# Seven-product block multiply extended to one FFN gate block and the mixer's gate-A projection, with that projection moved ahead of the SGU sections and the surrounding work re-timed

A Trainium2 kernel in Tile, reviewed for correctness before it was run.

## The reference

~~~python
import jax, jax.numpy as jnp
from jax import lax
import numpy as np
D_MODEL = 1024
BATCH = 1
SEQ = 256
DEPTH = 1
CHUNK = 64
Q_BLOCK = 128
FOX_HEAD_DIM = 128
N_FOX_HEADS = D_MODEL // FOX_HEAD_DIM
FOX_WIDTH = N_FOX_HEADS * FOX_HEAD_DIM
SGU_GROUP_DIM = 128
N_SGU_GROUPS = D_MODEL // SGU_GROUP_DIM
SGU_WIDTH = N_SGU_GROUPS * SGU_GROUP_DIM
SGU_LEN = 128
D_FF = 4 * D_MODEL
RMS_EPS = 1e-6
LN_EPS = 1e-5
COL_Q = 0
COL_K = COL_Q + FOX_WIDTH
COL_V = COL_K + FOX_WIDTH
COL_F = COL_V + FOX_WIDTH
COL_U = COL_F + N_FOX_HEADS
COL_SV = COL_U + SGU_WIDTH
COL_GA = COL_SV + SGU_WIDTH
COL_GB = COL_GA + D_MODEL
IN_WIDTH = COL_GB + D_MODEL
kernel_name = "fox_gmlp_gated_macaron_block"
def rmsnorm(x, g):
    xf = x.astype(jnp.float32)
    y = xf * lax.rsqrt(jnp.mean(xf * xf, axis=-1, keepdims=True) + RMS_EPS)
    return (y * g.astype(jnp.float32)).astype(x.dtype)
def swiglu(h, w_gate, w_up, w_down):
    return (jax.nn.silu(h @ w_gate) * (h @ w_up)) @ w_down
def forgetting_attention(q, k, v, f_logit, b_forget):
    B, S, H, D = q.shape
    nb = S // Q_BLOCK
    scale = 1.0 / np.sqrt(D).astype(np.float32)
    log_f = jax.nn.log_sigmoid(f_logit.astype(jnp.float32) + b_forget.astype(jnp.float32))
    c = jnp.cumsum(log_f, axis=1).transpose(0, 2, 1)
    kh = k.transpose(0, 2, 1, 3)
    vh = v.transpose(0, 2, 1, 3)
    qb = q.transpose(0, 2, 1, 3).reshape(B, H, nb, Q_BLOCK, D).transpose(2, 0, 1, 3, 4)
    cb = c.reshape(B, H, nb, Q_BLOCK).transpose(2, 0, 1, 3)
    k_pos = jnp.arange(S)
    def block(args):
        q_blk, c_blk, idx = args
        s = jnp.einsum('bhqd,bhkd->bhqk', q_blk, kh).astype(jnp.float32) * scale
        s = s + c_blk[..., :, None] - c[:, :, None, :]
        q_pos = idx * Q_BLOCK + jnp.arange(Q_BLOCK)
        s = jnp.where(k_pos[None, :] <= q_pos[:, None], s, -jnp.inf)
        p = jax.nn.softmax(s, axis=-1).astype(vh.dtype)
        return jnp.einsum('bhqk,bhkd->bhqd', p, vh)
    out = lax.map(block, (qb, cb, jnp.arange(nb)))
    return out.transpose(1, 0, 3, 2, 4).reshape(B, S, H * D)
def spatial_gating(u, v, ln_g, ln_b, w_s, b_s):
    B, S, W = v.shape
    G, C, L = N_SGU_GROUPS, SGU_GROUP_DIM, SGU_LEN
    vf = v.astype(jnp.float32).reshape(B, S, G, C)
    mu = jnp.mean(vf, axis=-1, keepdims=True)
    var = jnp.mean(jnp.square(vf - mu), axis=-1, keepdims=True)
    vn = ((vf - mu) * lax.rsqrt(var + LN_EPS)).reshape(B, S, W)
    vn = (vn * ln_g.astype(jnp.float32) + ln_b.astype(jnp.float32)).reshape(B, S // L, L, G, C)
    pos = jnp.arange(L)
    mask = (pos[None, :] // CHUNK) <= (pos[:, None] // CHUNK)
    w = jnp.where(mask[None], w_s.astype(jnp.float32), 0.0)
    mixed = jnp.einsum('gts,bnsgc->bntgc', w, vn) + b_s.astype(jnp.float32).T[None, None, :, :, None]
    return u * mixed.reshape(B, S, W).astype(u.dtype)
def setup_inputs(seed: int = 0) -> dict:
    key = jax.random.key(seed)
    ks = jax.random.split(key, 24)
    L, D, F = DEPTH, D_MODEL, D_FF
    nrm = lambda k, shape, fan_in: jax.random.normal(k, shape, jnp.float32) * (fan_in ** -0.5)
    gain = lambda k, shape: 1.0 + 0.05 * jax.random.normal(k, shape, jnp.float32)
    return {
        "x": jax.random.normal(ks[0], (BATCH, SEQ, D), jnp.float32),
        "ffn1_pre_g": gain(ks[1], (L, D)),
        "ffn1_w_gate": nrm(ks[2], (L, D, F), D),
        "ffn1_w_up": nrm(ks[3], (L, D, F), D),
        "ffn1_w_down": nrm(ks[4], (L, F, D), F),
        "ffn1_post_g": gain(ks[5], (L, D)),
        "mix_pre_g": gain(ks[6], (L, D)),
        "w_in": nrm(ks[7], (L, D, IN_WIDTH), D),
        "b_forget": jax.random.uniform(ks[8], (L, N_FOX_HEADS), jnp.float32, 2.0, 6.0),
        "sgu_ln_g": gain(ks[9], (L, SGU_WIDTH)),
        "sgu_ln_b": 0.02 * jax.random.normal(ks[10], (L, SGU_WIDTH), jnp.float32),
        "sgu_w_s": nrm(ks[11], (L, N_SGU_GROUPS, SGU_LEN, SGU_LEN), SGU_LEN),
        "sgu_b_s": 1.0 + 0.02 * jax.random.normal(ks[12], (L, N_SGU_GROUPS, SGU_LEN), jnp.float32),
        "w_out": nrm(ks[13], (L, D, D), D),
        "mix_post_g": gain(ks[14], (L, D)),
        "ffn2_pre_g": gain(ks[15], (L, D)),
        "ffn2_w_gate": nrm(ks[16], (L, D, F), D),
        "ffn2_w_up": nrm(ks[17], (L, D, F), D),
        "ffn2_w_down": nrm(ks[18], (L, F, D), F),
        "ffn2_post_g": gain(ks[19], (L, D)),
    }
def reference(x, ffn1_pre_g, ffn1_w_gate, ffn1_w_up, ffn1_w_down, ffn1_post_g,
              mix_pre_g, w_in, b_forget, sgu_ln_g, sgu_ln_b, sgu_w_s, sgu_b_s,
              w_out, mix_post_g, ffn2_pre_g, ffn2_w_gate, ffn2_w_up, ffn2_w_down,
              ffn2_post_g):
    B, S, D = x.shape
    H, HD = N_FOX_HEADS, FOX_HEAD_DIM
    for l in range(DEPTH):
        h = rmsnorm(x, ffn1_pre_g[l])
        x = x + 0.5 * rmsnorm(swiglu(h, ffn1_w_gate[l], ffn1_w_up[l], ffn1_w_down[l]), ffn1_post_g[l])
        h = rmsnorm(x, mix_pre_g[l])
        z = h @ w_in[l]
        q = z[..., COL_Q:COL_K].reshape(B, S, H, HD)
        k = z[..., COL_K:COL_V].reshape(B, S, H, HD)
        v = z[..., COL_V:COL_F].reshape(B, S, H, HD)
        f_logit = z[..., COL_F:COL_U]
        u_s = jax.nn.gelu(z[..., COL_U:COL_SV], approximate=False)
        v_s = jax.nn.gelu(z[..., COL_SV:COL_GA], approximate=False)
        gate_a = jax.nn.sigmoid(z[..., COL_GA:COL_GB])
        gate_b = jax.nn.sigmoid(z[..., COL_GB:IN_WIDTH])
        o_a = forgetting_attention(q, k, v, f_logit, b_forget[l])
        o_b = spatial_gating(u_s, v_s, sgu_ln_g[l], sgu_ln_b[l], sgu_w_s[l], sgu_b_s[l])
        merged = gate_a * o_a + gate_b * o_b
        x = x + rmsnorm(merged @ w_out[l], mix_post_g[l])
        h = rmsnorm(x, ffn2_pre_g[l])
        x = x + 0.5 * rmsnorm(swiglu(h, ffn2_w_gate[l], ffn2_w_up[l], ffn2_w_down[l]), ffn2_post_g[l])
    return x
_drawn_inputs = setup_inputs
def setup_inputs(seed=0):
    import zlib
    import numpy as np
    out = dict(_drawn_inputs(seed))
    spreads = {}
    factors = {'sgu_ln_g': 2.715, 'sgu_ln_b': 6.899, 'sgu_b_s': 5.957, 'ffn2_post_g': 3.609}
    for name, (base, spread) in spreads.items():
        noise = np.random.default_rng([zlib.crc32(name.encode()), seed]).standard_normal(out[name].shape)
        drawn = base * np.exp(spread * noise) if base else spread * noise
        out[name] = __import__('jax').numpy.asarray(drawn.astype(out[name].dtype))
    for name, factor in factors.items():
        out[name] = (out[name] * factor).astype(out[name].dtype)
    return out
~~~

## The kernel before

This version passed the check below.

~~~python
from contextlib import ExitStack
import numpy as np
import concourse.bass as bass
import concourse.tile as tile
from concourse import mybir
from concourse._compat import with_exitstack
F32 = mybir.dt.float32
F32R = mybir.dt.float32r
AF = mybir.ActivationFunctionType
ALU = mybir.AluOpType
AX = mybir.AxisListType
PSUM = bass.MemoryType.PSUM
P = 128
D = 1024
T = 256
NT = T // P
FF = 4096
NF = FF // P
KT = D // P
H = 8
HD = 128
RMS_EPS = 1e-6
LN_EPS = 1e-5
SCALE = 1.0 / float(np.sqrt(np.float32(HD)))
NB = 4
KEEP = 1
HOLD = 2
WARM = 14
FORGET, SCORES, TURN = 5, 3, 3
FAST1 = {(b, "u") for b in range(1, NB)}
FAST2 = {(b, "u") for b in range(1, NB)}
FASTM = set()
@with_exitstack
def block(ctx: ExitStack, tc: tile.TileContext, a: dict, out: bass.AP):
    nc = tc.nc
    const = ctx.enter_context(tc.tile_pool(name="const", bufs=1))
    raws = ctx.enter_context(tc.tile_pool(name="raws", bufs=5))
    wts = ctx.enter_context(tc.tile_pool(name="wts", bufs=4))
    gains = ctx.enter_context(tc.tile_pool(name="gains", bufs=2))
    mid = ctx.enter_context(tc.tile_pool(name="mid", bufs=10))
    big = ctx.enter_context(tc.tile_pool(name="big", bufs=3))
    part = ctx.enter_context(tc.tile_pool(name="part", bufs=1))
    aux = ctx.enter_context(tc.tile_pool(name="aux", bufs=1))
    small = ctx.enter_context(tc.tile_pool(name="small", bufs=4))
    psum = ctx.enter_context(tc.tile_pool(name="psum", bufs=8, space=PSUM))
    def bank(name):
        return psum.tile([P, 512], F32, tag="ps", name=name)
    def mid_tile(shape, name):
        return mid.tile(shape, F32, tag="m", name=name)
    const.tile([P, 96], F32, name="pad0")
    x = const.tile([P, NT, D], F32, name="x")
    nc.sync.dma_start(out=x[:, 0, :], in_=a["x"][0])
    xT = const.tile([P, KT, NT, 2, P], F32R, name="xT")
    ident = const.tile([P, P], F32, name="ident")
    nc.sync.dma_start(out=ident, in_=a["ident"])
    power = const.tile([P, 4], F32, name="power")
    const.tile([P, 32], F32, name="pad1")
    nc.vector.memset(power, -0.5)
    def gain(name, by=D):
        g = gains.tile([P, D], F32, tag="g", name=f"g_{name}")
        for c in range(0, D, by):
            nc.sync.dma_start(out=g[:, c:c + by], in_=a[name][:, c:c + by])
        return g
    def split(hi, lo, src):
        return [nc.scalar.copy(out=hi, in_=src),
                nc.vector.tensor_tensor(out=lo, in0=src, in1=hi.bitcast(F32), op=ALU.subtract)]
    def in_order(instructions):
        last = {}
        for i in instructions:
            if i.ins.engine in last:
                tc.add_manual_dep(i.ins, last[i.ins.engine], mybir.DependencyInfo(
                    mybir.DependencyClass.NoSync, mybir.DependencyReason.DATA), reason="in_order")
            last[i.ins.engine] = i.ins.name
    def load(src, name, parts=1):
        raw = raws.tile([P, 2048], F32, tag="raw", name=f"raw_{name}")
        for c in range(0, 2048, 2048 // parts):
            cs = slice(c, c + 2048 // parts)
            nc.sync.dma_start(out=raw[:, cs], in_=src[:, cs])
        return raw
    def parts_of(raw, name, parts=1, trace=None):
        hi = wts.tile([P, 2048], F32R, tag="hi", name=f"hi_{name}")
        lo = wts.tile([P, 2048], F32R, tag="lo", name=f"lo_{name}")
        for c in range(0, 2048, 2048 // parts):
            cs = slice(c, c + 2048 // parts)
            done = split(hi[:, cs], lo[:, cs], raw[:, cs])
            if trace is not None:
                trace.append(done)
        return hi, lo
    def quarter(src, name, parts=1):
        return parts_of(load(src, name), name, parts)
    pending = []
    def later(n, fn):
        pending.append([n, fn])
    def tick():
        now = [e for e in pending if e[0] <= 1]
        pending[:] = [e for e in pending if e[0] > 1]
        for e in pending:
            e[0] -= 1
        for e in now:
            e[1]()
    def square_sum(srcs, name, trace=None, shared=True):
        ms = small.tile([P, 2], F32, tag="ms", name=f"ms_{name}")
        for c, src in enumerate(srcs):
            if shared and c == 1:
                junk = mid_tile([P, 512], f"junk_{name}{c}")
                done = nc.vector.scalar_tensor_tensor(out=junk, in0=src, scalar=1.0 / D, in1=src, op0=ALU.mult,
                                                      op1=ALU.mult, accum_out=ms[:, c:c + 1])
                if trace is not None:
                    trace.append(done)
                continue
            junk = small.tile([P, 512], mybir.dt.bfloat16, tag="junk", name=f"junk_{name}{c}", bufs=1)
            nc.scalar.activation(out=junk, in_=src, func=AF.Square, scale=1.0 / 32.0, accum_out=ms[:, c:c + 1])
        return ms
    def rstd(ms, name, trace=None):
        r = small.tile([P, 1], F32, tag="r", name=f"r_{name}")
        done = [nc.vector.tensor_scalar(out=r, in0=ms[:, 0:1], scalar1=ms[:, 1:2], scalar2=RMS_EPS, op0=ALU.add,
                                        op1=ALU.add),
                nc.gpsimd.tensor_tensor(out=r, in0=r, in1=power[:, 0:1], op=ALU.pow)]
        if trace is not None:
            trace.extend(done)
        return r
    def halves(v):
        return [v[:, c * 512:(c + 1) * 512] for c in range(2)]
    def to_xT(t, c, src, name):
        ps = bank(f"tp_{name}{t}{c}")
        for i in range(4):
            nc.tensor.transpose(out=ps[:, i * P:(i + 1) * P], in_=src[:, i * P:(i + 1) * P], identity=ident)
        dst = xT[:, c * 4:c * 4 + 4, t]
        return split(dst[:, :, 0, :], dst[:, :, 1, :], ps.rearrange("p (k c) -> p k c", c=P))
    def normed(t, c, r, g, name):
        hn = mid_tile([P, 512], f"hn_{name}{t}{c}")
        return hn, nc.vector.scalar_tensor_tensor(out=hn, in0=halves(x[:, t])[c], scalar=r, in1=g[c], op0=ALU.mult,
                                                  op1=ALU.mult)
    def pre_norm(t, g, name):
        r = rstd(square_sum(halves(x[:, t]), f"{name}{t}"), f"{name}{t}")
        hs = [normed(t, c, r, halves(g), name)[0] for c in range(2)]
        def go():
            for c in range(2):
                to_xT(t, c, hs[c], name)
        return go
    def post_norm(t, ys, g, half, name):
        ms = square_sum(ys, f"{name}{t}", shared=False)
        ygs = []
        for c in range(2):
            yg = mid_tile([P, 512], f"yg_{name}{t}{c}")
            nc.vector.scalar_tensor_tensor(out=yg, in0=ys[c], scalar=half, in1=halves(g)[c], op0=ALU.mult, op1=ALU.mult)
            ygs.append(yg)
        r = rstd(ms, f"{name}{t}")
        for xc, yg in zip(halves(x[:, t]), ygs):
            nc.vector.scalar_tensor_tensor(out=xc, in0=yg, scalar=r, in1=xc, op0=ALU.mult, op1=ALU.add)
    def wide(ps, lhs):
        top = ps.rearrange("p (t a c) -> p t a c", a=2, c=P)[:, :, 0, :]
        for k in range(KT):
            hi, lo = lhs(k)
            nc.tensor.matmul(ps, lhsT=hi, rhs=xT[:, k], start=k == 0, stop=False, skip_group_check=True)
            nc.tensor.matmul(top, lhsT=lo, rhs=xT[:, k, :, 0, :], start=False, stop=k == KT - 1, skip_group_check=True)
    def wide_sum(ps, name, scale=1.0):
        pv = ps.rearrange("p (t a c) -> p t a c", a=2, c=P)
        n = pv.shape[1]
        low = mid_tile([P, n, P], f"low_{name}")
        nc.scalar.activation(out=low, in_=pv[:, :, 1, :], func=AF.Copy, scale=scale)
        s = mid_tile([P, n, P], f"s_{name}")
        if scale == 1.0:
            nc.vector.tensor_tensor(out=s, in0=pv[:, :, 0, :], in1=low, op=ALU.add)
        else:
            nc.vector.scalar_tensor_tensor(out=s, in0=pv[:, :, 0, :], scalar=scale, in1=low, op0=ALU.mult, op1=ALU.add)
        return s
    def proj(ps, t, w, kh, i, n):
        for k in range(i * 4 // n, (i + 1) * 4 // n):
            hi, lo = [v[:, k * 512:(k + 1) * 512] for v in w]
            for q, (xs, v) in enumerate(((0, hi), (0, lo), (1, hi))):
                nc.tensor.matmul(ps, lhsT=xT[:, kh * 4 + k, t, xs, :], rhs=v, start=kh == 0 and k == 0 and q == 0,
                                 stop=kh == 1 and k == 3 and q == 2)
    def section(src, name, done, first=None, within=None):
        for c in range(2):
            pss = [bank(f"{name}{t}{c}") for t in range(NT)]
            for kh in range(2):
                early = first and (c, kh) == (0, 0)
                w = first[kh] if first and c == 0 else quarter(src[c, kh], f"{name}{c}{kh}")
                for i in range(2):
                    if early:
                        for j in range(2):
                            if (i, j) == (1, 1):
                                within()
                            proj(pss[i], i, w, kh, j, 2)
                    else:
                        for t in range(NT):
                            proj(pss[t], t, w, kh, i, 2)
                    if kh == 1 and i == 1:
                        for t in range(NT):
                            done(t, c, pss[t])
                    yield
    def section_by_tile(src, name, done, parts=1):
        ws = {}
        for t in range(NT):
            for c in range(2):
                for kh in range(2):
                    if (c, kh) not in ws:
                        ws[c, kh] = quarter(src[c, kh], f"{name}{c}{kh}", parts)
                ps = bank(f"{name}{t}{c}")
                for kh in range(2):
                    proj(ps, t, ws[c, kh], kh, 0, 1)
                    if kh == 1:
                        done(t, c, ps)
                    yield
    def sums(name):
        kept = big.tile([P, NT, 2, 512], F32, tag="b", name=f"kept_{name}")
        for t in range(NT):
            for c in range(2):
                hi, lo = [xT[:, c * 4:c * 4 + 4, t, i, :].bitcast(F32) for i in range(2)]
                nc.vector.tensor_tensor(out=kept[:, t, c].rearrange("p (k c) -> p k c", c=P), in0=hi, in1=lo, op=ALU.add)
        a11, a12, a21, a22 = [kept[:, i, j] for i in range(2) for j in range(2)]
        parts = part.tile([P, 4, 4, 2, P], F32R, tag="p", name=f"parts_{name}")
        v = []
        for i, (p, q, op) in enumerate(((a21, a22, ALU.subtract), (0, a11, ALU.subtract), (a11, a21, ALU.subtract),
                                        (a12, 1, ALU.add))):
            p, q = [v[z] if isinstance(z, int) else z for z in (p, q)]
            v.append(mid_tile([P, 512], f"sum_{name}{i}"))
            nc.vector.tensor_tensor(out=v[i], in0=p, in1=q, op=op)
            split(parts[:, i, :, 0, :], parts[:, i, :, 1, :], v[i].rearrange("p (k c) -> p k c", c=P))
        return parts
    def fast(src, name, parts, done):
        def get(c, kh):
            return load(src[c, kh], f"{name}{c}{kh}")
        def lhs_x(kh, t):
            return lambda k, xs: xT[:, kh * 4 + k, t, xs, :]
        def lhs_s(i):
            return lambda k, xs: parts[0][:, i, k, xs, :]
        def product(ps, lhs, raw, nm, start):
            w = parts_of(raw, f"{name}{nm}")
            for k in range(4):
                hi, lo = [z[:, k * 512:(k + 1) * 512] for z in w]
                for q, (xs, z) in enumerate(((0, hi), (0, lo), (1, hi))):
                    nc.tensor.matmul(ps, lhsT=lhs(k, xs), rhs=z, start=start and k == 0 and q == 0,
                                     stop=k == 3 and q == 2, skip_group_check=True)
        def add(out, p, q):
            nc.vector.tensor_tensor(out=out, in0=p, in1=q, op=ALU.add)
        def more(raw, c, kh):
            nc.gpsimd.dma_start(out=raw, in_=src[c, kh], accum_op=ALU.add)
        def mixed(nm, p, q, op):
            o = mid_tile([P, 512], f"{name}{nm}")
            nc.vector.tensor_tensor(out=o, in0=p, in1=q, op=op)
            return o
        b11 = get(0, 0)
        a = bank(f"{name}A")
        product(a, lhs_x(0, 0), b11, "p1", True)
        p1 = mid_tile([P, 512], f"{name}p1")
        nc.scalar.copy(out=p1, in_=a)
        yield
        t1 = get(1, 0)
        more(t1, 0, 0)
        c = bank(f"{name}C")
        product(c, lhs_s(0), t1, "p5", True)
        yield
        b22 = get(1, 1)
        add(b11, t1, b22)
        b = bank(f"{name}B")
        product(b, lhs_s(1), b11, "p6", True)
        u2 = mixed("u2", b, p1, ALU.add)
        w = mixed("w", c, u2, ALU.subtract)
        yield
        b21 = get(0, 1)
        product(a, lhs_x(1, 0), b21, "p2", False)
        done(0, 0, a)
        yield
        t3 = get(1, 0)
        more(t3, 1, 1)
        d = bank(f"{name}D")
        product(d, lhs_s(2), t3, "p7", True)
        done(1, 1, mixed("y11", w, d, ALU.subtract))
        yield
        product(c, lhs_s(3), b22, "p3", False)
        done(0, 1, mixed("y01", c, u2, ALU.subtract))
        yield
        add(b11, b11, b21)
        product(d, lhs_x(1, 1), b11, "p4", False)
        done(1, 0, mixed("y10", d, u2, ALU.add))
        yield
    marks = {}
    def ffn(n, quick, done, before=None, after=None, first=None, within=None):
        gs, us, dn = a[f"g{n}"], a[f"u{n}"], a[f"dn{n}"]
        hTs, ys, downs, sgs = {}, {}, {}, {}
        def down(f, t, cs=(0, 1)):
            if f not in downs:
                w = quarter(dn[f // 2], f"d{n}_{f}")
                for i in range(2):
                    downs[f + i] = [v[:, i * 1024:(i + 1) * 1024] for v in w]
            if t not in ys:
                ys[t] = [bank(f"y{n}_{t}{c}") for c in range(2)]
            hi, lo = downs[f]
            for q, (xs, w) in enumerate(((0, hi), (0, lo), (1, hi))):
                for c in cs:
                    nc.tensor.matmul(ys[t][c], lhsT=hTs[f // 4][:, f % 4, t, xs, :], rhs=w[:, c * 512:(c + 1) * 512],
                                     start=f == 0 and q == 0, stop=f == NF - 1 and q == 2)
        def gate_done(b):
            def go(t, c, y):
                sg = mid_tile([P, 512], f"sg{n}_{b}{t}{c}")
                nc.scalar.activation(out=sg, in_=y, func=AF.Silu)
                sgs[t, c] = sg
            return go
        def up_done(b):
            def go(t, c, y):
                h = sgs[t, c]
                nc.vector.tensor_tensor(out=h, in0=y, in1=h, op=ALU.mult)
                def turn():
                    f4 = 2 * b + c
                    if f4 not in hTs:
                        hTs[f4] = big.tile([P, 4, NT, 2, P], F32R, tag="b", name=f"hT{n}_{f4}")
                    ps = bank(f"hp{n}_{b}{t}{c}")
                    for i in range(4):
                        nc.tensor.transpose(out=ps[:, i * P:(i + 1) * P], in_=h[:, i * P:(i + 1) * P], identity=ident)
                    marks[n, f4] = split(hTs[f4][:, :, t, 0, :], hTs[f4][:, :, t, 1, :],
                                         ps.rearrange("p (i c) -> p i c", c=P))[1]
                later(2, turn)
            return go
        side, parts = [], []
        for b in range(NB):
            steps = []
            for src, kind, fn in ((gs[b], "g", gate_done(b)), (us[b], "u", up_done(b))):
                nm = f"{kind}{n}_{b}"
                if (b, kind) == (0, "g"):
                    steps.append((section(src, nm, fn, first, within) if first else section_by_tile(src, nm, fn, 4), 8))
                elif (b, kind) in quick:
                    steps.append((fast(src, nm, parts, fn), 7))
                else:
                    steps.append((section(src, nm, fn), 8))
            total = sum(k for _, k in steps)
            keep = HOLD if b == NB - 1 else 0
            had, gone, at = len(side) - keep, 0, 0
            for gen, _ in steps:
                for _ in gen:
                    at += 1
                    if b == 0 and at == 4 and before:
                        before()
                    if b == 0 and at == 9 and quick:
                        parts.append(sums(f"f{n}"))
                    tick()
                    while had > 0 and gone < had * at // total:
                        f = side.pop(0)
                        down(f, 0)
                        down(f, 1)
                        gone += 1
            side += range(8 * b, 8 * b + 8)
        for f in side[:HOLD]:
            down(f, 0)
            down(f, 1)
            tick()
        late = side[HOLD:]
        for f in late:
            down(f, 0)
        done(0, ys[0])
        for f in late[:-KEEP]:
            down(f, 1)
        if after:
            after()
        for c in range(2):
            for f in late[-KEEP:]:
                down(f, 1, (c,))
        done(1, ys[1])
    def run(gen):
        for _ in gen:
            tick()
    def forget():
        mask = const.tile([P, P], F32, name="mask")
        nc.sync.dma_start(out=mask, in_=a["mask"])
        wf = small.tile([P, KT, H], F32, tag="wf", name="wf", bufs=1)
        nc.sync.dma_start(out=wf, in_=a["w_f"])
        bf = small.tile([H, 1], F32, tag="bf", name="bf", bufs=1)
        nc.sync.dma_start(out=bf, in_=a["b_forget"])
        wfs = aux.tile([P, KT, P], F32R, tag="aux", name="wfs")
        idr = const.tile([P, 2, P], F32R, name="idr")
        zero = const.tile([P, 1], F32, name="zero")
        pick = const.tile([2 * 32, H], F32R, name="pick")
        cs = small.tile([64, 3, P], F32R, tag="cs", name="cs", bufs=1)
        nc.vector.memset(zero, 0.0)
        with tc.issue_after(marks[1, 6].ins):
            nc.vector.tensor_copy(out=wfs, in_=zero.unsqueeze(2).broadcast_to([P, KT, P]))
            split(wfs[:, :, 0:H], wfs[:, :, 32:32 + H], wf)
            nc.vector.tensor_copy(out=idr[:, 0], in_=ident)
            nc.vector.tensor_copy(out=idr[:, 1], in_=mask)
            nc.vector.tensor_tensor(out=pick, in0=ident[0:64, 0:H], in1=ident[0:64, 32:32 + H], op=ALU.add)
            nc.vector.tensor_copy(out=cs, in_=zero[0:64].unsqueeze(2).broadcast_to([64, 3, P]))
        later(FORGET, lambda: forget_gates(wfs, bf, zero, cs))
        return cs, idr, pick
    def forget_gates(wfs, bf, zero, cs):
        fps = bank("fps")
        for k in range(KT):
            nc.tensor.matmul(fps, lhsT=wfs[:, k, :], rhs=xT[:, k], start=k == 0, stop=k == KT - 1)
        fv = fps.rearrange("p (t a c) -> p t a c", t=NT, a=2)
        fl = mid_tile([H, NT, P], "fl")
        fa = mid_tile([H, NT, P], "fa")
        nc.scalar.activation(out=fa, in_=fv[0:H, :, 1], func=AF.Identity, bias=bf)
        nc.vector.tensor_tensor(out=fl, in0=fv[0:H, :, 0], in1=fa, op=ALU.add)
        for part in range(2):
            fa = mid_tile([H, NT, P], f"fa{part}")
            nc.scalar.copy(out=fa, in_=fv[32:32 + H, :, part])
            nc.vector.tensor_tensor(out=fl, in0=fl, in1=fa, op=ALU.add)
        fa = mid_tile([H, NT, P], "fabs")
        nc.vector.scalar_tensor_tensor(out=fa, in0=fl, scalar=-1.0, in1=fl, op0=ALU.mult, op1=ALU.max)
        nc.scalar.activation(out=fa, in_=fa, func=AF.Exp, scale=-1.0)
        nc.scalar.activation(out=fa, in_=fa, func=AF.Ln, bias=1.0)
        nc.vector.tensor_scalar(out=fl, in0=fl, scalar1=-1.0, scalar2=0.0, op0=ALU.mult, op1=ALU.max)
        nc.vector.tensor_tensor(out=fl, in0=fl, in1=fa, op=ALU.add)
        cc = mid_tile([H, NT, P], "cc")
        fl, cf = [v.rearrange("p t c -> p (t c)") for v in (fl, cc)]
        nc.vector.tensor_tensor_scan(out=cf, data0=fl, data1=zero[0:H].broadcast_to([H, NT * P]), initial=0.0,
                                     op0=ALU.add, op1=ALU.add)
        nc.scalar.copy(out=cs[0:H, 0:2], in_=cc)
        nc.vector.tensor_tensor(out=cs[32:32 + H, 0:2], in0=cc, in1=cs[0:H, 0:2].bitcast(F32), op=ALU.subtract)
        nc.vector.tensor_copy(out=cs[:, 2], in_=cs[:, 0].bitcast(F32))
    def attention(v, cs, idr, pick):
        oA = big.tile([P, NT, D], F32, tag="b", name="oA")
        for h in range(H):
            w = quarter(a["w_qk"][h // 2, h % 2], f"qk{h}")
            qk = []
            for m in range(2):
                ps = bank(f"qk{h}{m}")
                hl = [z[:, m * 1024:(m + 1) * 1024].rearrange("p (k n) -> p k n", k=KT) for z in w]
                wide(ps, lambda k: [z[:, k, :] for z in hl])
                qk.append(wide_sum(ps, f"qk{h}{m}", SCALE if m == 0 else 1.0))
                if m == 1:
                    later(SCORES, lambda h=h, qk=qk: scores(h, qk, v, oA, cs, idr, pick))
                tick()
        return oA
    def scores(h, qk, v, oA, cs, idr, pick):
        q, k = qk
        S = bank(f"S{h}")
        sts = [S[:, 0:128], S[:, 128:384]]
        nc.tensor.matmul(S[:, 0:384], lhsT=pick[:, h:h + 1].broadcast_to([64, P]), rhs=cs, start=True, stop=False,
                         skip_group_check=True)
        nc.tensor.matmul(S[:, 0:256], lhsT=idr[:, 0, :], rhs=idr[:, 1:2, :].broadcast_to([P, 2, P]), start=False,
                         stop=False, skip_group_check=True)
        nc.tensor.matmul(sts[0], lhsT=q[:, 0, :], rhs=k[:, 0, :], start=False, stop=True, skip_group_check=True)
        nc.tensor.matmul(S[:, 128:256], lhsT=q[:, 1, :], rhs=k[:, 1, :], start=False, stop=True, skip_group_check=True)
        nc.tensor.matmul(S[:, 256:384], lhsT=q[:, 1, :], rhs=k[:, 0, :], start=False, stop=True, skip_group_check=True)
        nmx = small.tile([P, NT], F32, tag="nmx", name=f"nmx{h}")
        sm = small.tile([P, NT], F32, tag="sm", name=f"sm{h}")
        pr = mid_tile([P, 384], f"p{h}")
        for t in range(NT):
            nc.vector.tensor_reduce(out=nmx[:, t:t + 1], in_=sts[t], axis=AX.X, op=ALU.max, negate=True)
            nc.scalar.activation(out=pr[:, t * P:t * P + (t + 1) * P], in_=sts[t], func=AF.Exp,
                                 bias=nmx[:, t:t + 1], accum_out=sm[:, t:t + 1])
        rs = small.tile([P, NT], F32, tag="rs", name=f"rs{h}")
        nc.vector.reciprocal(out=rs, in_=sm)
        hc = slice(h * P, (h + 1) * P)
        def turn():
            tp = bank(f"pT{h}")
            for j in range(3):
                js = slice(j * P, (j + 1) * P)
                nc.tensor.transpose(out=tp[:, js], in_=pr[:, js], identity=ident)
            pT = mid_tile([P, 3, P], f"pT{h}")
            nc.scalar.copy(out=pT, in_=tp[:, 0:384].rearrange("p (j c) -> p j c", c=P))
            later(1, lambda: values(pT))
        def values(pT):
            O = bank(f"O{h}")
            nc.tensor.matmul(O[:, 0:P], lhsT=pT[:, 0, :], rhs=v[:, 0, hc], start=True, stop=True, skip_group_check=True)
            nc.tensor.matmul(O[:, P:2 * P], lhsT=pT[:, 1, :], rhs=v[:, 1, hc], start=True, stop=False, skip_group_check=True)
            nc.tensor.matmul(O[:, P:2 * P], lhsT=pT[:, 2, :], rhs=v[:, 0, hc], start=False, stop=True, skip_group_check=True)
            for t in range(NT):
                nc.vector.tensor_scalar_mul(oA[:, t, hc], O[:, t * P:(t + 1) * P], rs[:, t:t + 1])
        later(TURN, turn)
    def mixer(turn_in):
        v = big.tile([P, NT, D], F32, tag="b", name="v")
        def v_done(t, c, ps):
            nc.scalar.copy(out=v[:, t, c * 512:(c + 1) * 512], in_=ps)
        later(4, turn_in[1])
        kept = forget()
        run(section_by_tile(a["w_v"], "v", v_done, 4))
        parts = [sums("mx")] if FASTM else None
        def columns(src, name, done):
            run(fast(src, name, parts, done) if name in FASTM else section(src, name, done))
        oA = attention(v, *kept)
        ws = aux.tile([P, H, P], F32, tag="aux", name="ws")
        nc.vector.memset(ws[64:128, :, 0:64], 0.0)
        nc.sync.dma_start(out=ws[0:64], in_=a["w_s"][0:64])
        nc.sync.dma_start(out=ws[64:128, :, 64:128], in_=a["w_s"][64:128, :, 64:128])
        bs = const.tile([P, H], F32, name="bs")
        nc.sync.dma_start(out=bs, in_=a["b_s"])
        lng, lnb = gain("sgu_ln_g"), gain("sgu_ln_b")
        vn = big.tile([P, NT, D], F32, tag="b", name="vn")
        def sv_done(t, c, ps):
            g = vn[:, t, c * 512:(c + 1) * 512]
            nc.scalar.activation(out=g, in_=ps, func=AF.Gelu)
            st = small.tile([P, 4, 6], F32, tag="st", name=f"st{t}{c}")
            mv = small.tile([P, 4, 2], F32, tag="mv", name=f"mv{t}{c}")
            for i in range(4):
                nc.vector.bn_stats(out=st[:, i, :], in_=g[:, i * P:(i + 1) * P])
                nc.vector.bn_aggr(out=mv[:, i, :], in_=st[:, i, :])
            rl = small.tile([P, 4], F32, tag="rl", name=f"rl{t}{c}")
            nc.vector.tensor_scalar_add(rl, mv[:, :, 1], LN_EPS)
            nc.gpsimd.tensor_tensor(out=rl, in0=rl, in1=power, op=ALU.pow)
            for i in range(4):
                gi = g[:, i * P:(i + 1) * P]
                cc = slice(c * 512 + i * P, c * 512 + (i + 1) * P)
                nc.vector.scalar_tensor_tensor(out=gi, in0=gi, scalar=mv[:, i, 0:1], in1=lng[:, cc],
                                               op0=ALU.subtract, op1=ALU.mult)
                nc.vector.scalar_tensor_tensor(out=gi, in0=gi, scalar=rl[:, i:i + 1], in1=lnb[:, cc],
                                               op0=ALU.mult, op1=ALU.add)
        columns(a["w_sv"], "sv", sv_done)
        u = big.tile([P, NT, D], F32, tag="b", name="u")
        def u_done(t, c, ps):
            nc.scalar.activation(out=u[:, t, c * 512:(c + 1) * 512], in_=ps, func=AF.Gelu)
            def mix():
                mx = bank(f"mx{t}{c}")
                for i in range(4):
                    g = c * 4 + i
                    nc.tensor.matmul(mx[:, i * P:(i + 1) * P], lhsT=ws[:, g, :], rhs=vn[:, t, g * P:(g + 1) * P],
                                     start=True, stop=True)
                for i in range(4):
                    g = c * 4 + i
                    gc = slice(g * P, (g + 1) * P)
                    nc.vector.scalar_tensor_tensor(out=u[:, t, gc], in0=mx[:, i * P:(i + 1) * P], scalar=bs[:, g:g + 1],
                                                   in1=u[:, t, gc], op0=ALU.add, op1=ALU.mult)
            later(2 + t, mix)
        columns(a["w_u"], "u", u_done)
        def ga_done(t, c, ps):
            oc = oA[:, t, c * 512:(c + 1) * 512]
            sg = mid_tile([P, 512], f"sga{t}{c}")
            nc.scalar.activation(out=sg, in_=ps, func=AF.Sigmoid)
            nc.vector.tensor_tensor(out=oc, in0=oc, in1=sg, op=ALU.mult)
        columns(a["w_ga"], "ga", ga_done)
        ms = {}
        def turn_m(t):
            for c in range(2):
                to_xT(t, c, ms[t, c], "m")
        def gb_done(t, c, ps):
            cs = slice(c * 512, (c + 1) * 512)
            sg = mid_tile([P, 512], f"sgb{t}{c}")
            nc.scalar.activation(out=sg, in_=ps, func=AF.Sigmoid)
            nc.vector.tensor_tensor(out=sg, in0=u[:, t, cs], in1=sg, op=ALU.mult)
            nc.vector.tensor_tensor(out=sg, in0=oA[:, t, cs], in1=sg, op=ALU.add)
            ms[t, c] = sg
            if (t, c) == (1, 0):
                turn_m(0)
        run(section_by_tile(a["w_gb"], "gb", gb_done))
        gp, gn = gain("mix_post_g"), gain("ffn2_pre_g")
        ys, turn = {}, {}
        def wo_done(t, c, ps):
            ys[t, c] = ps
            if (t, c) == (0, 0):
                turn_m(1)
            if c == 1:
                post_norm(t, [ys[t, 0], ys[t, 1]], gp, 1.0, "pm")
                turn[t] = pre_norm(t, gn, "f2")
                if t == 0:
                    later(4, turn[0])
        run(section_by_tile(a["w_o"], "wo", wo_done))
        return turn
    idle = const.tile([P, 512], mybir.dt.bfloat16, name="idle")
    nc.vector.memset(idle, 0.0)
    warm = bank("warm")
    for _ in range(WARM):
        nc.tensor.matmul(warm, lhsT=idle[:, 0:P], rhs=idle, start=True, stop=True)
    g = halves(gain("ffn1_pre_g", 512))
    nc.sync.dma_start(out=x[:, 1, :], in_=a["x"][1])
    trace, splits, hn = [], [], {}
    def norm_of(t, c):
        hn[t, c], i = normed(t, c, rs[t], g, "f1")
        trace.append(i)
    def turn_of(t, c):
        trace.extend(to_xT(t, c, hn[t, c], "f1"))
    rs = []
    for t in range(NT):
        rs.append(rstd(square_sum(halves(x[:, t]), f"f1{t}", trace), f"f1{t}", trace))
        norm_of(t, 0)
    first = [parts_of(load(a["g1"][0][0, c], f"g1_0{c}", 4), f"g1_0{c}", 4, splits) for c in range(2)]
    turn_of(0, 0)
    trace.extend(splits[0])
    turn_of(1, 0)
    for i in splits[1:4]:
        trace.extend(i)
    norm_of(0, 1)
    norm_of(1, 1)
    def within():
        turn_of(0, 1)
        trace.extend(splits[4])
        turn_of(1, 1)
        for i in splits[5:]:
            trace.extend(i)
        in_order(trace)
    turn, gs = {}, []
    def done1(t, y):
        if not gs:
            gs.extend([gain("ffn1_post_g"), gain("mix_pre_g")])
        post_norm(t, y, gs[0], 0.5, "p1")
        turn[t] = pre_norm(t, gs[1], "mx")
    ffn(1, FAST1, done1, after=lambda: turn[0](), first=first, within=within)
    turn = mixer(turn)
    gp2 = gain("ffn2_post_g")
    def done2(t, y):
        post_norm(t, y, gp2, 0.5, "p2")
        for c in range(2):
            nc.sync.dma_start(out=out[t, :, c * 512:(c + 1) * 512], in_=x[:, t, c * 512:(c + 1) * 512])
    ffn(2, FAST2, done2, before=lambda: turn[1]())
def _dn(w):
    return np.ascontiguousarray(w.reshape(NF // 2, 2, P, D).transpose(0, 2, 1, 3)).reshape(NF // 2, P, 2048)
def _sec(w):
    w = w.reshape(2, 4, P, 2, 512)
    return np.ascontiguousarray(w.transpose(3, 0, 2, 1, 4)).reshape(2, 2, P, 2048)
def _blocks(w):
    return np.stack([_sec(w[:, b * 1024:(b + 1) * 1024]) for b in range(NB)])
def _qk(q, k):
    w = np.stack([q, k]).reshape(2, KT, P, H, HD)
    return np.ascontiguousarray(w.transpose(3, 2, 0, 1, 4)).reshape(H // 2, 2, P, 2048)
def kernel(**inputs):
    import concourse.bacc as bacc
    from concourse.bass_utils import run_bass_kernel_spmd
    i = {k: np.asarray(v) for k, v in inputs.items()}
    w = i["w_in"][0]
    d = D
    cols = {"q": 0, "k": d, "v": 2 * d, "f": 3 * d, "u": 3 * d + H, "sv": 4 * d + H, "ga": 5 * d + H, "gb": 6 * d + H}
    sec = {n: w[:, c:c + (H if n == "f" else d)] for n, c in cols.items()}
    mask = np.where(np.tril(np.ones((P, P), bool)), 0.0, -3e38).astype(np.float32)
    arrays = {
        "x": np.ascontiguousarray(i["x"].reshape(NT, P, D)),
        "ident": np.eye(P, dtype=np.float32),
        "mask": mask,
        "g1": _blocks(i["ffn1_w_gate"][0]),
        "u1": _blocks(i["ffn1_w_up"][0]),
        "dn1": _dn(i["ffn1_w_down"][0]),
        "g2": _blocks(i["ffn2_w_gate"][0]),
        "u2": _blocks(i["ffn2_w_up"][0]),
        "dn2": _dn(i["ffn2_w_down"][0]),
        "w_qk": _qk(sec["q"], sec["k"]),
        "w_f": np.ascontiguousarray(sec["f"].reshape(KT, P, H).transpose(1, 0, 2)),
        "w_o": _sec(i["w_out"][0]),
        "w_s": np.ascontiguousarray(i["sgu_w_s"][0].transpose(2, 0, 1)),
        "b_s": np.ascontiguousarray(i["sgu_b_s"][0].T),
        "b_forget": np.ascontiguousarray(i["b_forget"].reshape(H, 1)),
    }
    for n in ("v", "u", "sv", "ga", "gb"):
        arrays[f"w_{n}"] = _sec(sec[n])
    for n in ("ffn1_pre_g", "ffn1_post_g", "mix_pre_g", "mix_post_g", "ffn2_pre_g", "ffn2_post_g", "sgu_ln_g",
              "sgu_ln_b"):
        arrays[n] = np.ascontiguousarray(np.broadcast_to(i[n].reshape(1, D), (P, D)))
    nc = bacc.Bacc("TRN2", target_bir_lowering=False, num_devices=1)
    feeds, aps = {}, {}
    for n, v in arrays.items():
        feeds[f"in_{n}"] = v
        aps[n] = nc.dram_tensor(f"in_{n}", v.shape, mybir.dt.from_np(v.dtype), kind="ExternalInput").ap()
    out = nc.dram_tensor("out_0", (NT, P, D), F32, kind="ExternalOutput").ap()
    with tile.TileContext(nc) as tc:
        block(tc, aps, out)
    r = run_bass_kernel_spmd(nc, [feeds], core_ids=[0])
    return r.results[0]["out_0"].reshape(1, T, D)
~~~

## The change

The change uses the seven-product (Strassen-style) block multiply in more places: gate block 2 of both FFNs and the mixer's `ga` projection. Operand sums for the mixer are built during attention at head 5, and `ga` now runs straight after attention, so the tail of the attention heads overlaps its matmuls. In the FFNs the last weight sum moves from VectorE to an accumulating DMA issued early (`spaced`). The gate multiply and the last heads' value products are deferred by a few ticks so that TensorE does not wait on them.

~~~diff
--- before.py
+++ after.py
@@ -26,11 +26,11 @@
 KEEP = 1
 HOLD = 2
 WARM = 14
 FORGET, SCORES, TURN = 5, 3, 3
-FAST1 = {(b, "u") for b in range(1, NB)}
-FAST2 = {(b, "u") for b in range(1, NB)}
-FASTM = set()
+FAST1 = {(b, "u") for b in range(1, NB)} | {(2, "g")}
+FAST2 = FAST1
+FASTM = {"ga"}
 @with_exitstack
 def block(ctx: ExitStack, tc: tile.TileContext, a: dict, out: bass.AP):
     nc = tc.nc
     const = ctx.enter_context(tc.tile_pool(name="const", bufs=1))
@@ -218,9 +218,9 @@
             v.append(mid_tile([P, 512], f"sum_{name}{i}"))
             nc.vector.tensor_tensor(out=v[i], in0=p, in1=q, op=op)
             split(parts[:, i, :, 0, :], parts[:, i, :, 1, :], v[i].rearrange("p (k c) -> p k c", c=P))
         return parts
-    def fast(src, name, parts, done):
+    def fast(src, name, parts, done, spaced=False):
         def get(c, kh):
             return load(src[c, kh], f"{name}{c}{kh}")
         def lhs_x(kh, t):
             return lambda k, xs: xT[:, kh * 4 + k, t, xs, :]
@@ -257,8 +257,10 @@
         b = bank(f"{name}B")
         product(b, lhs_s(1), b11, "p6", True)
         u2 = mixed("u2", b, p1, ALU.add)
         w = mixed("w", c, u2, ALU.subtract)
+        if spaced:
+            more(b11, 0, 1)
         yield
         b21 = get(0, 1)
         product(a, lhs_x(1, 0), b21, "p2", False)
         done(0, 0, a)
@@ -271,9 +273,10 @@
         yield
         product(c, lhs_s(3), b22, "p3", False)
         done(0, 1, mixed("y01", c, u2, ALU.subtract))
         yield
-        add(b11, b11, b21)
+        if not spaced:
+            add(b11, b11, b21)
         product(d, lhs_x(1, 1), b11, "p4", False)
         done(1, 0, mixed("y10", d, u2, ALU.add))
         yield
     marks = {}
@@ -320,9 +323,9 @@
                 nm = f"{kind}{n}_{b}"
                 if (b, kind) == (0, "g"):
                     steps.append((section(src, nm, fn, first, within) if first else section_by_tile(src, nm, fn, 4), 8))
                 elif (b, kind) in quick:
-                    steps.append((fast(src, nm, parts, fn), 7))
+                    steps.append((fast(src, nm, parts, fn, True), 7))
                 else:
                     steps.append((section(src, nm, fn), 8))
             total = sum(k for _, k in steps)
             keep = HOLD if b == NB - 1 else 0
@@ -407,11 +410,13 @@
                                      op0=ALU.add, op1=ALU.add)
         nc.scalar.copy(out=cs[0:H, 0:2], in_=cc)
         nc.vector.tensor_tensor(out=cs[32:32 + H, 0:2], in0=cc, in1=cs[0:H, 0:2].bitcast(F32), op=ALU.subtract)
         nc.vector.tensor_copy(out=cs[:, 2], in_=cs[:, 0].bitcast(F32))
-    def attention(v, cs, idr, pick):
+    def attention(v, cs, idr, pick, between):
         oA = big.tile([P, NT, D], F32, tag="b", name="oA")
         for h in range(H):
+            if h == 5:
+                between()
             w = quarter(a["w_qk"][h // 2, h % 2], f"qk{h}")
             qk = []
             for m in range(2):
                 ps = bank(f"qk{h}{m}")
@@ -449,9 +454,9 @@
                 js = slice(j * P, (j + 1) * P)
                 nc.tensor.transpose(out=tp[:, js], in_=pr[:, js], identity=ident)
             pT = mid_tile([P, 3, P], f"pT{h}")
             nc.scalar.copy(out=pT, in_=tp[:, 0:384].rearrange("p (j c) -> p j c", c=P))
-            later(1, lambda: values(pT))
+            later(1 if h < 6 else 2, lambda: values(pT))
         def values(pT):
             O = bank(f"O{h}")
             nc.tensor.matmul(O[:, 0:P], lhsT=pT[:, 0, :], rhs=v[:, 0, hc], start=True, stop=True, skip_group_check=True)
             nc.tensor.matmul(O[:, P:2 * P], lhsT=pT[:, 1, :], rhs=v[:, 1, hc], start=True, stop=False, skip_group_check=True)
@@ -465,12 +470,18 @@
             nc.scalar.copy(out=v[:, t, c * 512:(c + 1) * 512], in_=ps)
         later(4, turn_in[1])
         kept = forget()
         run(section_by_tile(a["w_v"], "v", v_done, 4))
-        parts = [sums("mx")] if FASTM else None
+        parts = []
         def columns(src, name, done):
             run(fast(src, name, parts, done) if name in FASTM else section(src, name, done))
-        oA = attention(v, *kept)
+        oA = attention(v, *kept, between=lambda: parts.append(sums("mx")))
+        def ga_done(t, c, ps):
+            oc = oA[:, t, c * 512:(c + 1) * 512]
+            sg = mid_tile([P, 512], f"sga{t}{c}")
+            nc.scalar.activation(out=sg, in_=ps, func=AF.Sigmoid)
+            later(3, lambda: nc.vector.tensor_tensor(out=oc, in0=oc, in1=sg, op=ALU.mult))
+        columns(a["w_ga"], "ga", ga_done)
         ws = aux.tile([P, H, P], F32, tag="aux", name="ws")
         nc.vector.memset(ws[64:128, :, 0:64], 0.0)
         nc.sync.dma_start(out=ws[0:64], in_=a["w_s"][0:64])
         nc.sync.dma_start(out=ws[64:128, :, 64:128], in_=a["w_s"][64:128, :, 64:128])
@@ -512,14 +523,8 @@
                     nc.vector.scalar_tensor_tensor(out=u[:, t, gc], in0=mx[:, i * P:(i + 1) * P], scalar=bs[:, g:g + 1],
                                                    in1=u[:, t, gc], op0=ALU.add, op1=ALU.mult)
             later(2 + t, mix)
         columns(a["w_u"], "u", u_done)
-        def ga_done(t, c, ps):
-            oc = oA[:, t, c * 512:(c + 1) * 512]
-            sg = mid_tile([P, 512], f"sga{t}{c}")
-            nc.scalar.activation(out=sg, in_=ps, func=AF.Sigmoid)
-            nc.vector.tensor_tensor(out=oc, in0=oc, in1=sg, op=ALU.mult)
-        columns(a["w_ga"], "ga", ga_done)
         ms = {}
         def turn_m(t):
             for c in range(2):
                 to_xT(t, c, ms[t, c], "m")
~~~

## The check

The check is the build for the chip, then a run in the instruction-level simulator with its race detector on. The run must end, and the outputs must be finite and agree with the reference within bounds. The ways it can end:

A. it passes
B. a data race: two accesses to the same memory (SBUF, PSUM or DRAM) that nothing orders, a PSUM bank conflict among them
C. a semaphore race: a wait that different increments can meet, or an increment or clear that is not ordered with a wait and can change what the wait sees
D. deadlock or hang: instructions wait on each other for ever, whether the build finds the cycle, the simulator stops, or the run times out
E. NaN or inf turns up in an output or on the way
F. wrong values: finite, but they differ from the reference by more than the check allows
G. a read of memory that was never written or still holds another tile's data, or an access out of bounds
H. the build refuses the kernel: no space, an operand or instruction that the hardware rules do not allow, or a check of the builder such as low-precision accumulation
I. the chip stops the program with an error

## The review, before the run

**Highest risk: `oA` between the attention tail and the deferred gate multiply.** `values(h)` writes `oA[:, t, hc]`. The gate now reads and rewrites `oc = oA[:, t, c*512:(c+1)*512]` from `later(3, ...)`. Tile orders the two only as they are traced, so the tick counts decide which comes first.

`later(n)` fires on the n-th following `tick()`. Entries due on one tick run in list order. Call the tick after head 7, m=1 T0. `fast` yields seven times, giving T1 to T7.

- `later(SCORES, ...)` for head 7 is queued just before T0 with 3, so `scores(7)` runs at T2.
- `later(TURN, turn)` is queued at T2 with 3, so `turn` runs at T5.
- `later(1 if h < 6 else 2, ...)` is queued inside T5 with 2, so `values(7)` runs at T7.
- `done(0, 0, a)` precedes T4, so its multiply runs at T6. It covers heads 0–3, all finished.
- `done(1, 1, ...)` precedes T5 and is queued with 3, so its multiply also runs at T7.
- The multiplies for (0,1) and (1,0) run at T8 and T9, which is safe.

At T7 both the (1,1) multiply and `values(7)` are due. The multiply was appended before T5 began. `values(7)` was appended while T5's callbacks ran. After T5 the list is `[ga00, ga11, values7]`, so `now` at T7 is `[ga11, values7]`.

The multiply on `oA[:, 1, 512:1024]` is therefore traced before the write of `oA[:, 1, 896:1024]`. Tile sees a read with no producer in this tile, and then makes `values(7)` wait as a later writer.

The `big` pool has three slots, and FFN1's `hT` tiles, 2048 floats each, have already filled them. The 128 columns read still hold another tile's bytes, which the simulator refuses. If it let the read through, `values(7)` would overwrite the product and leave head 7, tokens 128–255, ungated. With the former delay of 1, `values(7)` would have run at T6 and this would be sound. `values(6)` runs at T5 and is safe.

**`spaced` accumulate.** `more(b11, 0, 1)` adds `src[0,1]`, the same block as `b21`, after p6's splits have read `b11`. Tile orders it after that read and before p4's split. Accumulation goes through GpSimd, as the Trainium skill's "DMA: Bandwidth & Descriptors" requires. The sum keeps its order, (t1+b22)+b21. Safe.

**Raw slots.** `b11`, `t1`, `b22`, `b21`, `t3` make at most five for five slots, and `t1` is free after the add and p5's split. Down-projection loads take freed slots. Safe.

**PSUM.** In the FFN four banks hold `ys`. `fast` holds at most A, C, B at p6, plus one `hp` bank, for eight in all. The accepted up blocks already use this pattern. In `ga`, four product banks at most plus the transient S, pT and O banks fit.

**`mid` slots (10).** At head 5, `q4`, `k4`, `pr2`, `pr3` plus about three sums come to seven. In `ga`, the peak is about seven with `sga`, `u2`, `w`, `y`, `pr7` and `pT6`. For gate block 2, four `sg` plus the temporaries stay below ten. No slot cycle is visible.

**`big` and `part`.** `v`, `oA` and `kept_mx` take three slots. `kept_mx` frees for `vn`, and `v` frees after `values(7)` for `u`. `parts_f1` is dead before `parts_mx`, which is dead before `parts_f2`.

**`xT` and `parts`.** `sums("mx")` runs after `turn_in[1]` has filled `xT` during `w_v`. `parts` is filled at head 5, before `fast` dereferences `parts[0]`.

**Tick budget.** Block 2 totals 7+7=14, and `had * at // total` still drains every down step.

**Numerics.** The product algebra is unchanged from the accepted up blocks, and fp32r hi/lo splits keep the precision.

The least trusted place is the pairing of `later(3, ...)` in `ga_done` with the two-tick delay in `turn` for head 7.

Chances: A 4%, B 1%, C 1%, D 4%, E 5%, F 7%, G 75%, H 2%, I 1%.

Forecast: G.

## The result

The version read memory that it had not written, or went out of bounds.

~~~text
RuntimeError: Attempt to read data for sbuf tensor oA_2209 (id: 303) accessed memory that's potentially conflicting with
  - hT1_6_1675 (line 311, id: 224)
~~~

## The repair

A later version passed the same check. Against the failing version:

~~~diff
--- before.py
+++ after.py
@@ -479,7 +479,7 @@
             oc = oA[:, t, c * 512:(c + 1) * 512]
             sg = mid_tile([P, 512], f"sga{t}{c}")
             nc.scalar.activation(out=sg, in_=ps, func=AF.Sigmoid)
-            later(3, lambda: nc.vector.tensor_tensor(out=oc, in0=oc, in1=sg, op=ALU.mult))
+            later(5, lambda: nc.vector.tensor_tensor(out=oc, in0=oc, in1=sg, op=ALU.mult))
         columns(a["w_ga"], "ga", ga_done)
         ws = aux.tile([P, H, P], F32, tag="aux", name="ws")
         nc.vector.memset(ws[64:128, :, 0:64], 0.0)
~~~

## Why

**The lines.** `columns(a["w_ga"], "ga", ga_done)` now directly follows `attention`, while head 7's work is still in `pending`. Two delays then meet: `later(3, lambda: nc.vector.tensor_tensor(out=oc, in0=oc, in1=sg, op=ALU.mult))` in `ga_done`, and `later(1 if h < 6 else 2, lambda: values(pT))` in `turn`. Nothing ties the gate to the heads it covers except these counts.

**The count.** An entry queued with n runs on the n-th later `tick()`; entries due together run in list order. Let T0 be the tick after head 7, m = 1. The seven yields of `fast` give T1 to T7.

- `scores(7)` is queued before T0 with 3 and runs at T2. It queues `turn` with 3, for T5. That queues `values(7)` with 2, for T7.
- `done(0, 0, a)` precedes T4, so its gate runs at T6. It needs only heads 0 to 3.
- `done(1, 1, ...)` precedes T5, so its gate also runs at T7. It was appended before T5's callbacks, so it stands ahead of `values(7)`.
- The gates for (0,1) and (1,0) run at T8 and T9, after `values(7)`.

**The message.** At T7 the (1,1) gate is traced first and reads `oA[:, 1, 512:1024]`. Heads 4 to 6 have been written there, but columns 896 to 1023 belong to head 7 and have no writer yet. Tile therefore has no producer for that part to wait on, and orders `values(7)` after the gate.

`oA` and an `hT` tile both hold 2048 floats per partition in pool `big`, which has three slots. The unwritten part, offsets 1920 to 2047, is the last block of the earlier `hT` tile, index `[3, 1, 1, :]`. Its bytes still belong to that tile, so the read of `oA_2209` is refused as conflicting with `hT1_6_1675`.

**The repair.** It changes one line, `later(3, ...)` to `later(5, ...)`. The gates move to T8, T9, T10 and T11, within the ticks of the `sv` section. All are now traced after `values(7)` at T7, so Tile sees the write first and makes the gate wait for it. This is a cure, because the multiply now takes head 7's real output. By the count a delay of 4 would also put the (1,1) gate at T8 (not run).

The order still rests on tick counts. Another yield count in `fast`, or another value of `SCORES` or `TURN`, could break it again.

**What has nothing to do with it.** The repaired version passes with every other line kept. That clears the `spaced` accumulating DMA, the fast gate block 2, `sums("mx")` at head 5, and the bank and slot counts.

**Not settled.** The message names two tiles, not the reading instruction or the columns; those come from the count above. Restoring the delay of 1 for heads 6 and 7 would put `values(7)` at T6, which the count also allows (not run).

## On a chip

By the code it would do harm: the gate would multiply stale bytes, then `values(7)` would overwrite columns 896 to 1023 for tokens 128 to 255, leaving head 7 ungated there and the output wrong with no error. This rests on the traced order in the code; nothing shown says the chip checks which tile owns SBUF bytes, and no chip run is shown.

## The review in hindsight

The review was right in letter and cause. The deciding step was to count ticks to the order of entries within one tick: "`now` at T7 is `[ga11, values7]`". Counting only which tick each entry falls on would have shown a tie and left the order open. It then went from "a read with no producer" to the earlier owner of the slot, and the message names an `hT1` tile as it expected.

One phrase is loose: "Tile sees a read with no producer in this tile" holds only for head 7's columns, since `values(4)` to `values(6)` had already written the rest of the range. The next paragraph of the review, in its sentence on the 128 columns, states it correctly.

Its checks of `spaced`, raw slots, PSUM and `mid` are supported by the repaired version, which keeps all those lines and passes.

## What to carry to other kernels

Where callbacks are deferred by counted ticks, the framework takes the order of two accesses to a tile from the order in which they are traced, so a reader that fires before its writer gets no wait for that write. When a section is moved or a delay changed, list the tick of each writer and each reader of a shared tile, and settle ties by the order in which the entries were queued. Check the last producer, here the last head, against every consumer range that covers it.
